# A change to a kernel

A Trainium2 kernel in raw Bass. Each change is traced through the code before it is run; then its result is given, and at the end why.

## The inputs

From the reference program:

~~~python
D_MODEL = 1024
BATCH = 1
SEQ = 2048
DEPTH = 1
D_MIX = D_MODEL
HG_HEADS = 4
HG_DK = 128
HG_DV = 128
HG_WIDTH = HG_HEADS * HG_DV
HG_CHUNK = 64
AT_HEADS = 8
AT_HEAD_DIM = 64
AT_WIDTH = AT_HEADS * AT_HEAD_DIM
DILATED_PATTERNS = ((128, 1), (512, 4), (2048, 16))
ATT_BLOCK = 128
ROPE_THETA = 10000.0
NORM_EPS = 1e-6
IN_SPLITS = (HG_HEADS * HG_DK, HG_HEADS * HG_DK, HG_WIDTH, HG_WIDTH,
             AT_WIDTH, AT_WIDTH, AT_WIDTH, AT_WIDTH)
IN_COLS = sum(IN_SPLITS)
kernel_name = "hgrn2_dilated_attn_parallel_hybrid"
_drawn_inputs = setup_inputs
def setup_inputs(seed: int = 0) -> dict:
    key = jax.random.key(seed)
    ks = jax.random.split(key, 8)
    x = jax.random.normal(ks[0], (BATCH, SEQ, D_MODEL), jnp.float32)
    norm_w = 1.0 + 0.02 * jax.random.normal(ks[1], (DEPTH, D_MODEL), jnp.float32)
    w_in = jax.random.normal(ks[2], (DEPTH, D_MODEL, IN_COLS), jnp.float32) * D_MODEL ** -0.5
    hgrn_lb_logits = 0.5 * jax.random.normal(ks[3], (DEPTH + 1, HG_HEADS * HG_DK), jnp.float32)
    hg_norm_w = 1.0 + 0.02 * jax.random.normal(ks[4], (DEPTH, HG_HEADS * HG_DV), jnp.float32)
    w_out = jax.random.normal(ks[5], (DEPTH, D_MIX, D_MODEL), jnp.float32) * D_MIX ** -0.5
    final_norm_w = 1.0 + 0.02 * jax.random.normal(ks[6], (D_MODEL,), jnp.float32)
    return {"x": x, "norm_w": norm_w, "w_in": w_in, "hgrn_lb_logits": hgrn_lb_logits,
            "hg_norm_w": hg_norm_w, "w_out": w_out, "final_norm_w": final_norm_w}
def setup_inputs(seed=0):
    import zlib
    import numpy as np
    out = dict(_drawn_inputs(seed))
    spreads = {}
    factors = {'norm_w': 4.613, 'hgrn_lb_logits': 2.71, 'hg_norm_w': 7.514, 'final_norm_w': 2.738}
    for name, (base, spread) in spreads.items():
        noise = np.random.default_rng([zlib.crc32(name.encode()), seed]).standard_normal(out[name].shape)
        drawn = base * np.exp(spread * noise) if base else spread * noise
        out[name] = __import__('jax').numpy.asarray(drawn.astype(out[name].dtype))
    for name, factor in factors.items():
        out[name] = (out[name] * factor).astype(out[name].dtype)
    return out
~~~

## The kernel

This version passes the check below. Parts that the changes do not touch are left out, as marked.

~~~python
import itertools
from contextlib import ExitStack
import numpy as np
import concourse.bass as bass
from concourse import mybir
F32 = mybir.dt.float32
F32R = mybir.dt.float32r
I32 = mybir.dt.int32
ALU = mybir.AluOpType
ACT = mybir.ActivationFunctionType
P = 128
SEQ, D = 2048, 1024
# ... lines 13 to 16 left out
AT_BLOCKS = AT_UNITS * 4
AT_TILES = AT_UNITS * 16
HG_PIECES = 4 * (2 * HG_UNITS + 3)
# ... lines 20 to 26 left out
PLAIN = 4
KEPT = 2
PAIRS = (TILES - PLAIN) // 2
BLOCKS_OF_PAIR = 7
PRODUCTS = 7
MX_SLOTS = 4
BLOCKS = 4
# ... lines 34 to 52 left out
        tiles = [("T", u, tile + i) for i in range(HG_TILES[u][b])]
# ... lines 54 to 79 left out
def filler_parts():
# ... lines 81 to 85 left out
    return [(kind, n, part) for kind, n in groups for part in range(PARTS)]
# ... lines 87 to 95 left out
def far_runs(tile):
    runs, kk, many = [], 0, tile // CH % BLOCKS + 1
    while kk < many:
        run = min(many - kk, FAR_SLOTS - far_slot(tile, kk) % FAR_SLOTS)
# ... lines 100 to 104 left out
def build(nc, x, w_groups, w_units, w_out, norm_w, gate_g, lb_logits, final_w, rope, near_mask, far_mask, tri_masks, out):
# ... lines 106 to 111 left out
    with ExitStack() as ctx:
# ... lines 113 to 115 left out
        def sem(name):
            return ctx.enter_context(nc.semaphore(name))
# ... lines 118 to 131 left out
        class Room:
            def __init__(self):
                self.at = 0
            def take(self, *shape):
# ... lines 136 to 141 left out
                elif len(shape) == 3:
# ... lines 143 to 222 left out
        T_RAW = (W_AT + 4096, W_AT, W_AT + 6144, W_AT + 2048)
        t_raw = [at(f"t_raw{i}", a, [4, 512]) for i, a in enumerate(T_RAW)]
# ... lines 225 to 243 left out
        def level_cols(l, i):
            first = (0, 256, 0, 256, 384)[l] + 64 * i
            return slice(first, first + 64)
# ... lines 247 to 256 left out
        x_landed0, x_landed1, xsq_done = sem("x_landed0"), sem("x_landed1"), sem("xsq_done")
        rstd_done, xn_done, xT_done = sem("rstd_done"), sem("xn_done"), sem("xT_done")
        un_done, uhi_done, ulo_done = sem("un_done"), sem("uhi_done"), sem("ulo_done")
        w_landed0, w_landed1, hi_done = sem("w_landed0"), sem("w_landed1"), sem("hi_done")
        lo_done, vz_ready, sig_done = sem("lo_done"), sem("vz_ready"), sem("sig_done")
        gate_done, gated, vg_stored0 = sem("gate_done"), sem("gated"), sem("vg_stored0")
        vg_stored1, q_ready, f_ready = sem("vg_stored1"), sem("q_ready"), sem("f_ready")
        sq_done, f_read, q_read = sem("sq_done"), sem("f_read"), sem("q_read")
        fk_ready, lev_ready, lev_mm = sem("fk_ready"), sem("lev_ready"), sem("lev_mm")
        lev_read, kt_mm, kt_read = sem("lev_read"), sem("kt_mm"), sem("kt_read")
        u_mm, st_ready, o_mm = sem("u_mm"), sem("st_ready"), sem("o_mm")
        osq_done, rs_done, out_done0 = sem("osq_done"), sem("rs_done"), sem("out_done0")
        out_done1, vg_loaded0, vg_loaded1 = sem("out_done1"), sem("vg_loaded0"), sem("vg_loaded1")
        out_stored0, out_stored1, cur_ready = sem("out_stored0"), sem("out_stored1"), sem("cur_ready")
        passed_sp, passed_dve, passed_pool = sem("passed_sp"), sem("passed_dve"), sem("passed_pool")
        lb_cur = sem("lb_cur")
        rs_half, dve_step, pool_step = sem("rs_half"), sem("dve_step"), sem("pool_step")
        a_ready, b_ready, z_ready = sem("a_ready"), sem("b_ready"), sem("z_ready")
        a_read, b_read, th_done = sem("a_read"), sem("b_read"), sem("th_done")
        z_done, roped, qk_hi = sem("z_done"), sem("roped"), sem("qk_hi")
        qk_lo, tab_landed = sem("qk_lo"), sem("tab_landed")
        ks_landed = [sem(f"ks_landed{h}") for h in range(2)]
        qd_landed = [sem(f"qd_landed{h}") for h in range(2)]
        mask_landed, s_ready, s_taken = sem("mask_landed"), sem("s_ready"), sem("s_taken")
        e_done, pt_mm, pt_near_far1 = sem("e_done"), sem("pt_mm"), sem("pt_near_far1")
        pt_far0, pv_mm, o_read = sem("pt_far0"), sem("pv_mm"), sem("o_read")
        nv_landed = [sem(f"nv_landed{s}") for s in range(NEAR_SLOTS)]
        fv_landed = [sem(f"fv_landed{s}") for s in range(2)]
        stat_stored, stat_landed, diff_done = sem("stat_stored"), sem("stat_landed"), sem("diff_done")
        exp_comb, wts_ready, wt_mm = sem("exp_comb"), sem("wts_ready"), sem("wt_mm")
        wt_read, comb_added, comb_done = sem("wt_read"), sem("comb_added"), sem("comb_done")
        comb_stored, wt_stored, wide_landed = sem("comb_stored"), sem("wt_stored"), sem("wide_landed")
        weighed, sin_done, k_first, k_second = sem("weighed"), sem("sin_done"), sem("k_first"), sem("k_second")
        wo_landed = [sem(f"wo_landed{s}") for s in range(8)]
        wo_hi_done, wo_lo_pool, wo_lo_dve = sem("wo_hi_done"), sem("wo_lo_pool"), sem("wo_lo_dve")
        fw_landed, mT_mm, mhi_done = sem("fw_landed"), sem("mT_mm"), sem("mhi_done")
# ... lines 293 to 299 stand in the diff
        xr_landed = [sem(f"xr_landed{i}") for i in range(MX_SLOTS)]
        mx_landed = [sem(f"mx_landed{i}") for i in range(MX_SLOTS)]
        at_landed = [sem(f"at_landed{i}") for i in range(AT_SLOTS)]
        x_landed = [x_landed0, x_landed1, sem("x_landed2"), sem("x_landed3")]
        w_landed = [w_landed0, w_landed1]
        w_first = [sem("w_first2"), sem("w_first3")]
        vg_stored = [vg_stored0, vg_stored1]
        vg_loaded = [vg_loaded0, vg_loaded1]
        out_stored = [out_stored0, out_stored1]
        fill = filler_parts()
        AHEAD = 12
        def fillers(tile, first, many):
            at_ = AHEAD + 6 * tile + first
            return fill[at_:at_ + many]
        def dst_of(piece):
            if piece < HG_PIECES:
                n, i = divmod(piece, 4)
                s = n % 2 if n <= 2 * HG_UNITS + 1 else 0
                return w_hi[s][:, 2 * i:2 * i + 2, :], w_lo[s][:, 2 * i:2 * i + 2, :], stage[piece % 2][:, :, :]
            if piece < HG_PIECES + 2:
                kind, half = 2, piece - HG_PIECES
            else:
                kind, half = divmod((piece - HG_PIECES - 2) % 6, 2)
            st_ = stage[piece % 2][:, :, :].rearrange("p a b -> p (a b)").rearrange("p (k c) -> p k c", k=4)
            rows = slice(4 * half, 4 * half + 4)
            if kind == 2:
                return z_hi[:, rows, :], z_lo[:, rows, :], st_
            cols = slice(P * kind, P * kind + P)
            return w_hi[1][:, rows, cols], w_lo[1][:, rows, cols], st_
        def gather_keys(queue, n, heads=(0, 1)):
            cols = slice((n % BLOCKS) * BT, (n % BLOCKS + 1) * BT)
            for h in heads:
                for z in range(2):
                    queue.dma_start(ks[h][64 * z:64 * z + 64, cols].bitcast(F32),
                                    turned[z][64 + 32 * h:96 + 32 * h, :, :].bitcast(F32)).then_inc(ks_landed[h], 16)
        def first_raw(i):
# ... lines 336 to 342 left out
        def unit_pieces(v):
            first = HG_PIECES + 2 + 6 * (v - 1)
            return range(first, first + 6)
# ... lines 346 to 348 left out
        def _(sp):
# ... lines 350 to 398 left out
            for kind, u, i in HG_STEPS:
# ... lines 400 to 402 left out
                elif kind == "G":
                    load_piece(2 * u + 2, i)
                elif kind == "H":
                    load_piece(2 * u + 3, i)
                elif kind == "Z":
# ... lines 408 to 414 left out
                elif kind == "T":
# ... lines 416 to 440 left out
            def load_far(T):
                v, t = divmod(T, TILES)
                for kk, many in far_runs(T):
                    z = far_slot(T, kk) % FAR_SLOTS
                    src = v_dram[v // 2, kk * BT:(kk + many) * BT, (v % 2) * P:(v % 2 + 1) * P]
                    sp.dma_start(far_v[:, z:z + many, :], src.rearrange("(k m c) n -> c m k n", c=CH, m=P)[T % CH])\
# ... lines 447 to 557 left out
            def load_inputs(t):
                after(mT_mm, t - PLAIN + 1)
                load_mixed(t)
                after(mlo_done, t - PLAIN + 1)
# ... lines 562 to 569 left out
            load_inputs(PLAIN)
            load_inputs(PLAIN + 1)
            load_rows(PLAIN)
            load_rows(PLAIN + 1)
            load_inputs(PLAIN + 2)
            store(0)
            load_inputs(PLAIN + 3)
            store(1)
            store(2)
            load_rows(PLAIN + 2)
# ... lines 580 to 582 left out
            load_rows(PLAIN + 3)
            for p in range(2, PAIRS):
                first = PLAIN + 2 * p
# ... lines 586 to 588 left out
                after(comb_stored, 16 * (AT_BLOCKS - 3 + first // CH))
                for t in (first, first + 1):
# ... lines 591 to 593 left out
                for t in (first, first + 1):
                    load_attended(t)
                for t in (first, first + 1):
                    store(t - MX_SLOTS)
                for t in (first, first + 1):
# ... lines 599 to 604 left out
        def _(pe):
# ... lines 606 to 640 left out
            def idle_transposes(many):
                for _ in range(many):
# ... lines 643 to 671 left out
            def scan_block(u, b, beside):
# ... lines 673 to 678 left out
                for l, (ka, qa) in enumerate(level_ops):
                    for c in range(CH):
                        later = qa[:, c * P:(c + 1) * P].rearrange("p (n s h) -> p n s h", s=2, h=4 << l)[:, :, 1, :] if 0 < l < COMPACT else None
                        for z in range(1 if l >= COMPACT else 2):
# ... lines 683 to 685 left out
                            elif l < COMPACT:
# ... lines 687 to 714 left out
            for at_, (kind, u, b) in enumerate(HG_STEPS):
# ... lines 716 to 719 left out
                elif kind == "M":
# ... lines 721 to 726 left out
                elif kind == "O":
                    read_out(u, b)
                elif kind == "T" and (kind, u, b) not in started:
                    run(value_tile(u, b))
            def filler_matmuls(kind, n, part):
                v, b = divmod(n, BLOCKS)
                bk = bank[filler_bank(kind, n)]
                if part == 0:
# ... lines 735 to 740 left out
                    elif kind == "B":
# ... lines 742 to 757 left out
                k = part
# ... lines 759 to 761 left out
                if k == KT_N - 1:
                    last.then_inc({"A": a_ready, "B": b_ready, "Z": z_ready}[kind], 1)
                yield last
            def filler(kind, n, part):
                for _ in filler_matmuls(kind, n, part):
                    pass
            def output_matmuls(t, half, k):
                if k == 0:
# ... lines 770 to 775 left out
                    elif t == 1:
                        pe.wait_ge(hsum_done, half + 1)
                    elif t == 2:
# ... lines 779 to 790 left out
            def between(T, first, many):
                if T <= AT_TILES - 4:
                    return itertools.chain.from_iterable(filler_matmuls(*f) for f in fillers(T, first, many))
                at_ = 6 * (T - (AT_TILES - 3)) + first - 2
                return itertools.chain.from_iterable(output_matmuls(*f) for f in out_fill[max(at_, 0):at_ + many])
            def mixed_transposes(t):
# ... lines 797 to 799 left out
                elif t == 1:
                    pe.wait_ge(z_done, AT_BLOCKS)
                elif t < 4:
# ... lines 803 to 810 left out
            for kind in "AB":
                for part in range(PARTS):
                    filler(kind, 0, part)
            for t in range(TILES):
                run(phase1_tile(DENSE + 1, t, "dense"))
            for kind, n, part in fill[0:AHEAD]:
                filler(kind, n, part)
# ... lines 818 to 953 left out
            def pair_transposes(p):
                first = PLAIN + 2 * p
                for t in (first, first + 1):
                    pe.wait_ge(mx_landed[t % MX_SLOTS], 16 * (t // MX_SLOTS + 1))
                if p == 0:
                    pe.wait_ge(mlo_done, PLAIN)
# ... lines 960 to 962 left out
                for t in (first, first + 1):
# ... lines 964 to 977 left out
            def pair_products(p):
# ... lines 979 to 981 left out
                if p == 0:
                    pe.wait_ge(hsum_done, 2 * PLAIN - 2)
                elif p == 1:
                    pe.wait_ge(hsum_done, 2 * PLAIN)
# ... lines 986 to 1010 left out
            for t in range(1, PLAIN):
                if t + 1 < PLAIN:
                    mixed_transposes(t + 1)
                for half in range(1 if t == 1 else 0, 2):
                    if t == PLAIN - 1 and half == 1:
# ... lines 1016 to 1022 left out
        def _(act):
            def split_hi(n, i, slot):
                if not (isinstance(n, int) and n == 0):
                    act.wait_ge(w_landed[i % 2], n * 32 + 16 * (i // 2))
                elif i < 2:
# ... lines 1028 to 1067 left out
            for kind, u, b in HG_STEPS:
# ... lines 1069 to 1072 left out
                elif kind == "W":
# ... lines 1074 to 1076 left out
                elif kind == "P":
# ... lines 1078 to 1080 left out
                elif kind == "K":
# ... lines 1082 to 1086 left out
                elif kind == "M":
# ... lines 1088 to 1090 left out
                elif kind == "O":
# ... lines 1092 to 1098 left out
                elif kind == "T":
# ... lines 1100 to 1136 left out
                act.wait_ge(pv_mm, T)
                nc.scalar.copy(pT[2][:, 0:g + 1, :].rearrange("p a b -> p (a b)"), bank[4][:, 0:P * (g + 1)]).then_inc(pt_near_far1, 1)
            def take_output(T):
                n, j = divmod(T, CH)
                act.wait_ge(pv_mm, T + 2 if j == 0 else T + 1)
                if T == 0:
                    act.wait_ge(vg_stored[0], (DENSE + 2) * 128)
                    act.wait_ge(vg_stored[1], (DENSE + 2) * 128)
                act.wait_ge(weighed, 2 * n)
                half = 2 * P * (T % 2)
                nc.scalar.copy(o_nf[:, :, j * P:(j + 1) * P], bank[6][:, half:half + 2 * P].rearrange("p (f t) -> p f t", f=2)).then_inc(o_read, 1)
            def exp_differences(n):
                act.wait_ge(diff_done, n + 1)
                nc.scalar.activation(ea[:, :, :], ea[:, :, :], ACT.Exp)
                nc.scalar.activation(eb[:, :, :], eb[:, :, :], ACT.Exp).then_inc(exp_comb, 1)
            def load_out_weights(j):
                act.wait_ge(z_ready, AT_BLOCKS - 3 + j // 4)
                rows = slice(2 * (j % 4), 2 * (j % 4) + 2)
                nc.scalar.dma_start(wo_raw[j // 4][:, rows, :], w_out[j // 4, :, rows, :]).then_inc(wo_landed[j], 16)
            def load_quarter(i):
                k_half, n_half = ((0, 0), (1, 1), (0, 1), (1, 0))[i]
                nc.scalar.dma_start(t_raw[i][:, :, :], w_out[n_half, :, 4 * k_half:4 * k_half + 4, :]).then_inc(t_landed[i], 16)
            def out_weights_hi(j):
                act.wait_ge(wo_landed[j], 16)
                rows = slice(2 * (j % 4), 2 * (j % 4) + 2)
                nc.scalar.copy(wo_hi[j // 4][:, rows, :], wo_raw[j // 4][:, rows, :]).then_inc(wo_hi_done, 1)
            def mixed_hi(t):
                act.wait_ge(at_landed[t % AT_SLOTS], 16 * (t // AT_SLOTS + 1))
                if t >= 2:
                    act.wait_ge(y_ready, 2 * (t - 1))
                nc.scalar.copy(mT_hi[t % 2][:, 4:8, :], at_in[t % AT_SLOTS][:, :, :])
                act.wait_ge(mT_mm, t + 1)
                nc.scalar.copy(mT_hi[t % 2][:, 0:4, :].rearrange("p a b -> p (a b)"), turn_bank(t)[:, :]).then_inc(mhi_done, 1)
            for T in range(AT_TILES + 1):
                n, i = divmod(T, CH)
# ... lines 1172 to 1177 stand in the diff
                    gather_keys(nc.scalar, n + 1, (0,))
                if T < AT_TILES:
                    exps(T, 0)
                if T >= 1:
                    take_far1(T - 1)
                if T < AT_TILES:
                    exps(T, 1)
                if n in (AT_BLOCKS - 3, AT_BLOCKS - 2):
                    load_out_weights(4 * (n - AT_BLOCKS + 3) + i)
                if 1 <= n < AT_BLOCKS and i == weights_step(n) - 1:
                    exp_differences(n - 1)
                if i == 1 and n + 1 < AT_BLOCKS:
                    queries_keys_hi(n + 1)
                if i == 2 and g != 3:
                    act.wait_ge(qk_lo, n + 2)
                    gather_keys(nc.scalar, n + 1, (0,))
                if T == AT_TILES - 3:
                    mixed_hi(1)
                if i == (0 if n == AT_BLOCKS - 1 else 2) and T < AT_TILES:
                    act.wait_ge(z_ready, n + 1)
                    if 1 <= n < AT_BLOCKS - 1:
                        act.wait_ge(comb_done, n)
                    nc.scalar.activation(gate_of(n), bank[filler_bank("Z", n)][:, :], ACT.Tanh, scale=0.5).then_inc(th_done, 1)
                for z in {0: (T - 1,), 1: (), 2: (T - 2, T - 1), 3: (T - 1,)}[i]:
                    if z >= 0:
                        take_output(z)
                if v + 1 < AT_UNITS and (g, i) in ((1, 3), (2, 0), (3, 2)):
                    z = ((1, 3), (2, 0), (3, 2)).index((g, i))
                    if z < 2:
                        act.wait_ge((a_ready, b_ready)[z], 4 * v + 4)
                    else:
                        act.wait_ge(z_ready, 4 * v + 4)
                    split_unit_hi(unit_pieces(v + 1)[2 * z])
                    split_unit_hi(unit_pieces(v + 1)[2 * z + 1])
                if T == AT_TILES - 4:
# ... lines 1213 to 1221 stand in the diff
                            2 * z + 2 if z < PLAIN else PRODUCTS * ((z - PLAIN) // 2) + 6 + z % 2)
                if z >= 1:
# ... lines 1224 to 1231 stand in the diff
                if name == "A11":
                    act.wait_ge(mT_mm, first + 2)
                    if p >= 1:
                        act.wait_ge(product_done, PRODUCTS * (p - 1) + 1)
                    src = turn_bank(first)[:, :].rearrange("p (a b) -> p a b", a=4)
                elif name in ("A12", "A22"):
                    t = first if name == "A12" else first + 1
                    act.wait_ge(at_landed[t % AT_SLOTS], 16 * (t // AT_SLOTS + 1))
                    if p >= 1:
                        act.wait_ge(product_done, PRODUCTS * (p - 1) + {"A12": 4, "A22": 7}[name])
                    elif name == "A22":
                        act.wait_ge(y_ready, 2 * PLAIN)
                    src = at_in[t % AT_SLOTS][:, :, :]
                else:
                    if name in ("S1", "S2"):
                        act.wait_ge(sum_made, 2 * p + {"S1": 1, "S2": 2}[name])
                    else:
                        act.wait_ge(diff_made, 2 * p + {"S3": 1, "S4": 2}[name])
                    src = parts[name][2][:, :, :]
                nc.scalar.copy(parts[name][0][:, :, :], src).then_inc(part_hi, 1)
            mixed_hi(2)
            square(0)
# ... lines 1254 to 1266 stand in the diff
                more = p + 1 < PAIRS
                if more:
                    half_hi(p + 1, "A11")
                act.wait_ge(product_done, PRODUCTS * p + 2)
                if p >= 1:
                    act.wait_ge(taken, PRODUCTS * (p - 1) + 5)
                else:
                    act.wait_ge(fin_stored[0], 16)
                nc.scalar.copy(p5_copy, pair_banks(p)[2][:, :]).then_inc(p5_kept, 1)
                if more:
                    for name in ("S1", "S2", "A12", "S3"):
                        half_hi(p + 1, name)
                square(PLAIN + 2 * p)
                if more:
                    half_hi(p + 1, "S4")
                square(PLAIN + 2 * p + 1)
                if more:
                    half_hi(p + 1, "A22")
        @block.gpsimd
        def _(pool):
            def split_lo(n, i, slot):
                pool.wait_ge(hi_done, n * 4 + (i + 1))
                raw = first_raw(i) if isinstance(n, int) and n == 0 else stage[i % 2][:, :, :]
                nc.gpsimd.tensor_tensor(w_lo[slot][:, 2 * i:2 * i + 2, :], raw,
                                        w_hi[slot][:, 2 * i:2 * i + 2, :].bitcast(F32), ALU.subtract)\
                    .then_inc(lo_done, 1)
            def split_unit_lo(piece):
                hi, lo, raw = dst_of(piece)
                pool.wait_ge(hi_done, piece + 1)
                nc.gpsimd.tensor_tensor(lo, raw, hi.bitcast(F32), ALU.subtract).then_inc(lo_done, 1)
            def phase1_tile(U, t, beside):
                z = vg_tile[t % 2][:, P:GC]
                if not (isinstance(U, int) and U >= HG_UNITS):
                    pool.wait_ge(sig_done, U * 16 + (t + 1))
                    nc.gpsimd.tensor_tensor(z, z, sg_tile[t % 2][:, :], ALU.mult).then_inc(gate_done, 1)
# ... lines 1302 to 1330 left out
            for kind, u, b in HG_STEPS:
# ... lines 1332 to 1335 left out
                elif kind == "V":
                    split_lo(2 * u + 2, b, 0)
                elif kind == "W":
                    split_lo(2 * u + 3, b, 1)
                elif kind == "K":
# ... lines 1341 to 1349 left out
                elif kind == "O":
# ... lines 1351 to 1359 left out
                elif kind == "T":
# ... lines 1361 to 1365 left out
            def keys_first(n, pieces):
                pool.wait_ge(lo_done, pieces)
                if n == AT_BLOCKS - 1:
                    pool.wait_ge(wo_lo_pool, 1)
                if n >= 3:
                    pool.wait_ge(comb_done, n - 2)
                if n >= 2:
                    pool.wait_ge(wts_ready, n - 1)
                pool.wait_ge(sin_done, n + 1)
                nc.gpsimd.tensor_tensor(r1[64:128, :].rearrange("p (c m) -> p c m", c=CH), classes(t1[64:128, :]), classes(t3[64:128, :]),
                                        ALU.subtract).then_inc(k_first, 1)
            def keys_second(n):
                pool.wait_ge(b_read, n + 1)
                pool.wait_ge(k_first, n + 1)
                nc.gpsimd.tensor_tensor(t3[64:128, :].rearrange("p (c m) -> p c m", c=CH), classes(t1[64:128, :]), classes(t2[64:128, :]),
                                        ALU.add).then_inc(k_second, 1)
                pool.wait_ge(k_second, n + 1)
            def combine(n):
                pool.wait_ge(wide_landed, 32 * (n + 1))
                pool.wait_ge(o_read, 4 * (n + 1))
                nc.gpsimd.tensor_tensor(wide[:, 0, :], wide[:, 0, :], o_nf[:, 0, :], ALU.mult).then_inc(weighed, 1)
                far = wide[:, 1, :].rearrange("p (m c) -> p m c", c=CH)
                nc.gpsimd.tensor_tensor(far, far, o_nf[:, 1, :].rearrange("p (c m) -> p m c", c=CH), ALU.mult).then_inc(weighed, 1)
                pool.wait_ge(weighed, 2 * n + 2)
                nc.gpsimd.tensor_tensor(wide[:, 0, :], wide[:, 0, :], wide[:, 1, :], ALU.add).then_inc(comb_added, 1)
                pool.wait_ge(z_done, n + 1)
                pool.wait_ge(comb_added, n + 1)
                nc.gpsimd.tensor_tensor(wide[:, 0, :], wide[:, 0, :], gate_of(n), ALU.mult).then_inc(comb_done, 1)
            keys_first(0, HG_PIECES)
            keys_second(0)
            split_unit_lo(HG_PIECES)
            split_unit_lo(HG_PIECES + 1)
            split = HG_PIECES + 2
            def out_weights_lo(j):
                pool.wait_ge(wo_hi_done, j + 1)
# ... lines 1401 to 1414 stand in the diff
                if v + 1 < AT_UNITS and (g, i) in ((2, 0), (2, 1), (3, 3)):
                    z = ((2, 0), (2, 1), (3, 3)).index((g, i))
                    if z == 1:
                        keys_second(n + 1)
                    split_unit_lo(unit_pieces(v + 1)[2 * z])
                    split_unit_lo(unit_pieces(v + 1)[2 * z + 1])
                    split += 2
                if i == 0 and n + 1 < AT_BLOCKS:
                    keys_first(n + 1, split)
                if i == 1 and n + 1 < AT_BLOCKS and not (v + 1 < AT_UNITS and g == 2):
                    keys_second(n + 1)
                if i == weights_step(n) and n >= 1:
                    combine(n - 1)
                for j in {AT_TILES - 10: (0,), AT_TILES - 7: (2,), AT_TILES - 6: (4,), AT_TILES - 4: (6,)}.get(T, ()):
                    out_weights_lo(j)
            nc.gpsimd.memset(o_half[:, :], -0.5).then_inc(pool_step, 1)
            own += 1
            def inverse_rms(t):
                nonlocal own
                pool.wait_ge(hsq_done, t + 1)
                nc.gpsimd.tensor_scalar(ms_f[:, t:t + 1], ms_f[:, t:t + 1], 1.0 / D, EPS, ALU.mult, ALU.add).then_inc(pool_step, 1)
                own += 1
                pool.wait_ge(pool_step, own)
                nc.gpsimd.tensor_tensor(rs_f[:, t:t + 1], ms_f[:, t:t + 1], o_half[:, :], ALU.pow).then_inc(frs_done, 1)
            def difference(p, name):
                t = PLAIN + 2 * p + (1 if name == "S3" else 0)
                pool.wait_ge(sum_made, 2 * p + 2)
                if p >= 1:
                    pool.wait_ge(product_done, PRODUCTS * (p - 1) + {"S3": 5, "S4": 6}[name])
                else:
                    pool.wait_ge(y_ready, 2 * PLAIN - 2)
# ... lines 1446 to 1457 stand in the diff
            combine(AT_BLOCKS - 1)
            for p in range(PAIRS):
                if p + 1 < PAIRS:
                    difference(p + 1, "S3")
                inverse_rms(PLAIN + 2 * p)
                if p + 1 < PAIRS:
                    difference(p + 1, "S4")
                inverse_rms(PLAIN + 2 * p + 1)
        @block.vector
        def _(dve):
            count = [0]
            def tick(ins):
                count[0] += 1
                ins.then_inc(dve_step, 1)
                return count[0]
            def settle(upto=None):
                dve.wait_ge(dve_step, upto or count[0])
            def restart():
                settle()
                dve.sem_clear(dve_step)
                count[0] = 0
            def tt(dst, a_, b_, op=ALU.mult):
                return nc.vector.tensor_tensor(dst, a_, b_, op)
            def low_parts(t):
                dve.wait_ge(uhi_done, t + 1)
                tt(u_lo[:, :, t * P:(t + 1) * P], un[t % 2], u_hi[:, :, t * P:(t + 1) * P].bitcast(F32),
                   ALU.subtract).then_inc(ulo_done, 1)
            dve.wait_ge(const_ready, 17)
            for step in range(TILES + 2):
                t = step - 1
                if step == 2:
                    low_parts(0)
                if 0 <= t < TILES:
                    dve.wait_ge(xT_done, t + 1)
                    if t >= 2:
# ... lines 1493 to 1507 left out
                if step == 2:
# ... lines 1509 to 1511 left out
                    nc.vector.tensor_tensor(lb_in, lb_in, lb_tmp[:, None, :].to_broadcast([P, 2, HG_UNITS]),
                                            ALU.subtract).then_inc(lb_step, 1)
# ... lines 1514 to 1536 left out
            def hg_part():
                for kind, u, b in HG_STEPS:
                    if kind == "N" and u > 0:
                        restart()
                    elif kind == "P":
# ... lines 1542 to 1544 left out
                    elif kind == "L":
# ... lines 1546 to 1615 left out
                    elif kind == "M":
# ... lines 1617 to 1619 left out
                        for l in range(LEVELS):
# ... lines 1621 to 1630 left out
                            elif l < COMPACT:
                                h = 4 << l
                                sel = tri[:, l:l + 1, 0:P // 2].to_broadcast([P, CH, P // 2])
                                into = st.rearrange("p c (n s h) -> p c n s h", s=2, h=h)[:, :, :, 1, :]
                                last = nc.vector.copy_predicated(into, sel.rearrange("p c (n h) -> p c n h", h=h),
                                                                 src.rearrange("p c (n h) -> p c n h", h=h))
                            else:
                                for z in range(2):
                                    into = st.rearrange("p (i z) t -> p z i t", z=2)[:, z]
                                    if l == COMPACT:
                                        tick(nc.vector.tensor_copy(into[0:32, :, 32:64], src[64 * z:64 * z + 32, :, 0:32]))
                                        last = nc.vector.tensor_copy(into[64:96, :, 96:128], src[64 * z + 32:64 * z + 64, :, 32:64])
                                    else:
                                        last = nc.vector.tensor_copy(into[0:64, :, 64:128], src[64 * z:64 * z + 64, :, :])
# ... lines 1645 to 1660 left out
                    elif kind == "Z":
# ... lines 1662 to 1683 left out
            def rope_first(n):
                dve.wait_ge(b_ready, n + 1)
# ... lines 1686 to 1689 left out
                tick(tt(r1[0:64, :], t1[0:64, :], t3[0:64, :], ALU.subtract))
# ... lines 1691 to 1697 left out
            def queries_keys_lo(n):
                dve.wait_ge(qk_hi, n + 1)
                tt(turned[0][:, 1, :], r1[:, :], turned[0][:, 0, :].bitcast(F32), ALU.subtract)
                tt(turned[1][:, 1, :], t3[:, :], turned[1][:, 0, :].bitcast(F32), ALU.subtract).then_inc(qk_lo, 1)
            def lows(T, far):
# ... lines 1703 to 1705 left out
                for h in range(2):
                    first = 2 if j == 0 else 1
                    dve.wait_ge(s_ready, 3 * T + (2 + h if far else first))
# ... lines 1709 to 1722 left out
            def differences(n):
# ... lines 1724 to 1730 left out
                tick(tt(ea[:, :, :], top[:, :, :], near[:, :, 0:2], ALU.subtract))
                tt(eb[:, :, :], top[:, :, :], far[:, :, 0:2], ALU.subtract).then_inc(diff_done, 1)
# ... lines 1733 to 1746 left out
            def take_weights(n):
                dve.wait_ge(wt_mm, n + 1)
                if n >= 1:
                    dve.wait_ge(comb_stored, 16 * n)
                nc.vector.tensor_copy(wide[0:16, 1, 0:P], bank[5][0:16, 0:P]).then_inc(wt_read, 1)
            def out_weights_lo(j):
                dve.wait_ge(wo_hi_done, j + 1)
                rows = slice(2 * (j % 4), 2 * (j % 4) + 2)
                tt(wo_lo[j // 4][:, rows, :], wo_raw[j // 4][:, rows, :], wo_hi[j // 4][:, rows, :].bitcast(F32), ALU.subtract)\
                    .then_inc(wo_lo_dve, 1)
            def mixed_lo(t):
                dve.wait_ge(mhi_done, t + 1)
                tt(mT_lo[t % 2][:, 4:8, :], at_in[t % AT_SLOTS][:, :, :], mT_hi[t % 2][:, 4:8, :].bitcast(F32), ALU.subtract)
                tt(mT_lo[t % 2][:, 0:4, :].rearrange("p a b -> p (a b)"), turn_bank(t)[:, :],
                   mT_hi[t % 2][:, 0:4, :].rearrange("p a b -> p (a b)").bitcast(F32), ALU.subtract).then_inc(mlo_done, 1)
            def residual(z, q):
                dve.wait_ge(y_ready, 2 * z + q + 1)
                dve.wait_ge(xr_landed[z % MX_SLOTS], 16 * (z // MX_SLOTS + 1))
                cols = slice(512 * q, 512 * q + 512)
                tt(sum_of(z)[:, cols], y_bank(z, q)[:, :], xr[z % MX_SLOTS][:, cols], ALU.add).then_inc(hsum_done, 1)
# ... lines 1767 to 1772 left out
            for T in range(AT_TILES):
# ... lines 1774 to 1779 left out
                if i == weights_step(n) and n >= 1:
                    take_weights(n - 1)
                if i == 1 and n + 1 < AT_BLOCKS:
                    rope_second(n + 1)
                if T == AT_TILES - 2:
                    mixed_lo(1)
                if i == 2 and n + 1 < AT_BLOCKS:
                    queries_keys_lo(n + 1)
                if T == AT_TILES - 3:
                    mixed_lo(0)
                if i == (1 if n == AT_BLOCKS - 1 else 3):
                    dve.wait_ge(th_done, n + 1)
                    nc.vector.scalar_tensor_tensor(out=gate_of(n), in0=gate_of(n), scalar=1.0, in1=bank[filler_bank("Z", n)][:, :],
                                                   op0=ALU.add, op1=ALU.mult).then_inc(z_done, 1)
                if i == 0 and n >= 2:
                    dve.wait_ge(stat_stored, 16 * (n - 1))
                lows(T, 0)
                if T >= 1:
                    take_far0(T - 1)
                lows(T, 1)
                if i == weights_step(n) - 1 and n >= 1:
                    differences(n - 1)
                if i == 0 and n + 1 < AT_BLOCKS:
                    rope_first(n + 1)
                if i == weights_step(n) - 1 and n >= 1:
                    mix_weights(n - 1)
                if T == AT_TILES - 2:
                    residual(0, 0)
                for j in {AT_TILES - 9: (1,), AT_TILES - 6: (3,), AT_TILES - 5: (5,), AT_TILES - 3: (7,)}.get(T, ()):
                    out_weights_lo(j)
            take_far0(AT_TILES - 1)
            residual(0, 1)
            def finished(z):
                dve.wait_ge(frs_done, z + 1)
                if z == 0:
                    dve.wait_ge(fw_landed, 16)
# ... lines 1816 to 1824 stand in the diff
            def attended(p, row):
                return at_in[(PLAIN + 2 * p + row) % AT_SLOTS][:, :, :]
            def first_sum(p):
                t = PLAIN + 2 * p + 1
                dve.wait_ge(mT_mm, t + 1)
                dve.wait_ge(at_landed[t % AT_SLOTS], 16 * (t // AT_SLOTS + 1))
                if p >= 1:
                    dve.wait_ge(product_done, PRODUCTS * (p - 1) + 2)
                tt(parts["S1"][2][:, :, :], turned_half(p, 1), attended(p, 1), ALU.add).then_inc(sum_made, 1)
            def second_sum(p):
                dve.wait_ge(sum_made, 2 * p + 1)
                if p >= 1:
                    dve.wait_ge(product_done, PRODUCTS * (p - 1) + 3)
                tt(parts["S2"][2][:, :, :], parts["S1"][2][:, :, :], turned_half(p, 0), ALU.subtract).then_inc(sum_made, 1)
            def half_lo(p, name):
                made = BLOCKS_OF_PAIR * p
                dve.wait_ge(part_hi, made + 1 + ("A11", "S1", "S2", "A12", "S3", "S4", "A22").index(name))
                if name == "S1":
                    dve.wait_ge(sum_made, 2 * p + 2)
                elif name == "S2":
                    dve.wait_ge(diff_made, 2 * p + 2)
                src = {"A11": turned_half(p, 0), "A12": attended(p, 0), "A22": attended(p, 1)}.get(name)
                if src is None:
                    src = parts[name][2][:, :, :]
                tt(parts[name][1][:, :, :], src, parts[name][0][:, :, :].bitcast(F32), ALU.subtract).then_inc(part_lo, 1)
            def take(p, row, half, add, product, order):
                t = PLAIN + 2 * p + row
                dve.wait_ge(product_done, PRODUCTS * p + product)
                if order in (1, 2, 4, 7):
                    dve.wait_ge(xr_landed[t % MX_SLOTS], 16 * (t // MX_SLOTS + 1))
                else:
                    dve.wait_ge(taken, PRODUCTS * p + {3: 1, 5: 4, 6: 2}[order])
                cols = xr[t % MX_SLOTS][:, 512 * half:512 * half + 512]
                tt(cols, add, cols, ALU.add).then_inc(taken, 1)
            def prepared_first(p):
                if p < PAIRS:
                    half_lo(p, "A11")
                    first_sum(p)
            mixed_lo(2)
            for q in range(2):
                residual(1, q)
            differences(AT_BLOCKS - 1)
# ... lines 1867 to 1898 stand in the diff
                    combination_lo(3, 4)
                    prepared_first(p + 1)
                if more:
                    second_sum(p + 1)
                    half_lo(p + 1, "S1")
                take(p, 0, 0, by, 4, 3)
                if more:
                    half_lo(p + 1, "A12")
                take(p, 1, 1, bx, 5, 4)
                dve.wait_ge(p5_kept, p + 1)
                take(p, 1, 1, p5_copy, 5, 5)
                if more:
                    half_lo(p + 1, "S3")
                take(p, 0, 1, bz, 6, 6)
                take(p, 1, 0, bx, 7, 7)
                if more:
                    half_lo(p + 1, "S2")
                    half_lo(p + 1, "S4")
            for z in (TILES - 2, TILES - 1):
                finished(z)
def constants():
    half = HD // 2
    inv = (np.float32(1.0) / np.power(np.float32(10000.0), np.arange(half, dtype=np.float32) / np.float32(half))).astype(np.float32)
    ang = (np.arange(SEQ, dtype=np.float32)[:, None] * inv[None, :]).astype(np.float32)
    rope = np.stack([np.cos(ang), np.sin(ang)], 0).astype(np.float32).reshape(2, BLOCKS, BT, half).transpose(1, 3, 0, 2)
    rope = np.concatenate([rope * np.float32(s) for s in (-(HD ** -0.5), -(HD ** -0.5), 1.0, 1.0)], 1)
    qi = np.arange(P)[:, None]
    dist = qi + P - np.arange(2 * P)[None, :]
    near = np.where((dist >= 0) & (dist <= 128), 0.0, -MASKED).astype(np.float32)
    near = near.reshape(P, 2, 32, CH).transpose(0, 1, 3, 2).reshape(P, 2 * P)
    step = qi + (CH - 1) * P - np.arange(BT)[None, :]
    times = ((step >= 0) & (step <= 128)).astype(np.int64) + ((step >= 0) & (step % 4 == 0))
    far = np.where(times > 0, -np.log(np.maximum(times, 1)), -MASKED).astype(np.float32)
    si, ti = np.arange(P)[:, None], np.arange(P)[None, :]
    tri = [(si // 8 == ti // 8) & (si <= ti)]
# ... lines 1934 to 1938 left out
def kernel(x, norm_w, w_in, hgrn_lb_logits, hg_norm_w, w_out, final_norm_w):
# ... lines 1940 to 1949 left out
    for v in range(AT_UNITS):
# ... lines 1951 to 1953 left out
        if v == 0:
            first = np.concatenate(kinds[:2], 1)
    groups += [tiles_of(w[:, 6, 0:2, :].reshape(D, GC)), tiles_of(first), tiles_of(w[:, 6, 2:4, :].reshape(D, GC))]
# ... lines 1957 to 1978 left out
~~~

## The check

Each version is built for the chip and then run in the instruction-level simulator with its race detector on. The run must end, and the outputs must be finite and agree with the reference within bounds. A version can fail by a data race, a semaphore race, a deadlock, NaN or inf, wrong values, a read of memory that it has not written, or a refusal by the build. The simulator fills memory that was never written with NaN and refuses most reads of bytes that still belong to an earlier tile.

## Change 1, to the kernel above

~~~diff
--- before.py
+++ after.py
@@ -293,7 +293,8 @@
         mlo_done, y_ready, hsum_done = sem("mlo_done"), sem("y_ready"), sem("hsum_done")
         hsq_done, frs_done, fin_done = sem("hsq_done"), sem("frs_done"), sem("fin_done")
         fin_stored = [sem("fin_stored0"), sem("fin_stored1")]
-        t_landed, t_made = [sem(f"t_landed{i}") for i in range(4)], sem("t_made")
+        t_landed = [sem(f"t_landed{i}") for i in range(4)]
+        t_pool, t_dve = sem("t_pool"), sem("t_dve")
         t_hi_done, t_lo_done = sem("t_hi_done"), sem("t_lo_done")
         part_hi, part_lo, sum_made, diff_made = sem("part_hi"), sem("part_lo"), sem("sum_made"), sem("diff_made")
         product_done, taken, p5_kept = sem("product_done"), sem("taken"), sem("p5_kept")
@@ -1172,6 +1173,10 @@
                 v, g = divmod(n, BLOCKS)
                 if T >= 1:
                     take_near(T - 1)
+                if T == AT_TILES:
+                    act.wait_ge(b_ready, AT_BLOCKS)
+                    for part in (0, 2):
+                        load_quarter(part)
                 if i == 3 and g == 3 and n + 1 < AT_BLOCKS:
                     act.wait_ge(s_ready, 3 * T + 3)
                     act.wait_ge(qk_lo, n + 2)
@@ -1213,9 +1218,8 @@
                     mixed_hi(0)
                 if AT_TILES - 10 <= T < AT_TILES - 2:
                     out_weights_hi(T - (AT_TILES - 10))
-            act.wait_ge(b_ready, AT_BLOCKS)
             act.wait_ge(z_ready, AT_BLOCKS)
-            for i in (0, 2, 1, 3):
+            for i in (1, 3):
                 load_quarter(i)
             def square(z):
                 act.wait_ge(taken if z >= PLAIN else hsum_done,
@@ -1224,8 +1228,8 @@
                     act.wait_ge(hsq_done, z)
                 h = sum_of(z)
                 nc.scalar.activation(hsq[:, :], h[:, :], ACT.Square, accum_out=ms_f[:, z:z + 1]).then_inc(hsq_done, 1)
-            def combination_hi(i, made):
-                act.wait_ge(t_made, made)
+            def combination_hi(i, made, many):
+                act.wait_ge(made, many)
                 nc.scalar.copy(t_hi[i][:, :, :], t_raw[i][:, :, :]).then_inc(t_hi_done, 1)
             def half_hi(p, name):
                 first = PLAIN + 2 * p
@@ -1254,13 +1258,13 @@
             exp_differences(AT_BLOCKS - 1)
             mixed_hi(3)
             square(1)
-            combination_hi(0, 1)
-            combination_hi(2, 2)
+            combination_hi(0, t_pool, 1)
+            combination_hi(2, t_dve, 1)
+            combination_hi(1, t_dve, 2)
             square(2)
-            combination_hi(1, 3)
+            combination_hi(3, t_pool, 2)
             for name in ("A11", "S1", "S2", "A12", "S3", "S4"):
                 half_hi(0, name)
-            combination_hi(3, 4)
             square(3)
             half_hi(0, "A22")
             for p in range(PAIRS):
@@ -1401,14 +1405,12 @@
                 rows = slice(2 * (j % 4), 2 * (j % 4) + 2)
                 nc.gpsimd.tensor_tensor(wo_lo[j // 4][:, rows, :], wo_raw[j // 4][:, rows, :], wo_hi[j // 4][:, rows, :].bitcast(F32),
                                         ALU.subtract).then_inc(wo_lo_pool, 1)
-            def combination(into, first, second, made):
+            def combination(into, first, second):
                 for i in (first, second):
                     pool.wait_ge(t_landed[i], 16)
-                if made > 1:
-                    pool.wait_ge(t_made, made - 1)
                 for k in range(4):
                     last = nc.gpsimd.tensor_tensor(t_raw[into][:, k, :], t_raw[first][:, k, :], t_raw[second][:, k, :], ALU.subtract)
-                last.then_inc(t_made, 1)
+                last.then_inc(t_pool, 1)
             for T in range(AT_TILES + 1):
                 n, i = divmod(T, CH)
                 v, g = divmod(n, BLOCKS)
@@ -1446,12 +1448,11 @@
                 nc.gpsimd.tensor_tensor(parts[name][2][:, :, :], at_in[t % AT_SLOTS][:, :, :], parts["S2"][2][:, :, :],
                                         ALU.subtract).then_inc(diff_made, 1)
             inverse_rms(0)
-            combination(0, 2, 0, 1)
+            combination(0, 2, 0)
             inverse_rms(1)
-            combination(2, 1, 2, 2)
-            combination(1, 1, 0, 3)
+            pool.wait_ge(t_dve, 2)
+            combination(3, 3, 1)
             inverse_rms(2)
-            combination(3, 3, 1, 4)
             difference(0, "S3")
             difference(0, "S4")
             inverse_rms(3)
@@ -1816,9 +1817,18 @@
                 h = sum_of(z)
                 nc.vector.scalar_tensor_tensor(out=h[:, :], in0=h[:, :], scalar=rs_f[:, z:z + 1], in1=fw[:, :],
                                                op0=ALU.mult, op1=ALU.mult).then_inc(fin_done, 1)
+            def combination(into, first, second):
+                dve.wait_ge(t_pool, 1)
+                dve.wait_ge(t_landed[1], 16)
+                if into == 1:
+                    dve.wait_ge(t_dve, 1)
+                tt(t_raw[into][:, :, :], t_raw[first][:, :, :], t_raw[second][:, :, :], ALU.subtract).then_inc(t_dve, 1)
             def combination_lo(i, order):
                 dve.wait_ge(t_hi_done, order)
-                dve.wait_ge(t_made, 4 if i == 1 else 3)
+                if i == 0:
+                    dve.wait_ge(t_dve, 2)
+                elif i == 1:
+                    dve.wait_ge(t_pool, 2)
                 tt(t_lo[i][:, :, :], t_raw[i][:, :, :], t_hi[i][:, :, :].bitcast(F32), ALU.subtract).then_inc(t_lo_done, 1)
             def turned_half(p, row):
                 return turn_bank(PLAIN + 2 * p + row)[:, :].rearrange("p (a b) -> p a b", a=4)
@@ -1867,32 +1877,34 @@
             finished(0)
             mixed_lo(3)
             mix_weights(AT_BLOCKS - 1)
+            combination(2, 1, 2)
             residual(2, 0)
+            combination(1, 1, 0)
             finished(1)
             residual(2, 1)
             combination_lo(0, 1)
-            residual(3, 0)
+            combination_lo(1, 3)
             half_lo(0, "A11")
             first_sum(0)
             second_sum(0)
             half_lo(0, "S1")
             half_lo(0, "A12")
+            residual(3, 0)
             finished(2)
-            residual(3, 1)
-            combination_lo(1, 3)
             for name in ("S3", "S2", "S4"):
                 half_lo(0, name)
-            take_weights(AT_BLOCKS - 1)
             for p in range(PAIRS):
                 more = p + 1 < PAIRS
                 bx, by, bz = (bk[:, :] for bk in pair_banks(p))
                 take(p, 0, 0, bx, 1, 1)
+                if p == 0:
+                    residual(PLAIN - 1, 1)
+                    combination_lo(2, 2)
+                    take_weights(AT_BLOCKS - 1)
                 half_lo(p, "A22")
                 for z in ((PLAIN - 1,) if p == 0 else (PLAIN + 2 * p - 2, PLAIN + 2 * p - 1)):
                     finished(z)
-                if p == 0:
-                    combination_lo(2, 2)
-                else:
+                if p >= 1:
                     prepared_first(p + 1)
                 take(p, 0, 1, bx, 3, 2)
                 if p == 0:
~~~

### Trace

1. The diff, in order:
 - Semaphores: `t_made` becomes `t_pool` and `t_dve`. `t_landed` keeps its four members, so the net growth is one semaphore.
 - ACT loop: at `T == AT_TILES`, quarters 0 and 2 load into `t_raw[0]` and `t_raw[2]` (W_AT+4096 and W_AT+6144) after `b_ready`. After the loop only quarters 1 and 3 load.
 - ACT `combination_hi` takes a semaphore and a count. The order becomes 0, 2, 1, square(2), 3, parts, square(3), A22.
 - Pool `combination` increments `t_pool`. Pool keeps combinations 0 and 3.
 - DVE gets combinations 2 and 1, incrementing `t_dve`. `combination_lo` has new waits.
 - DVE tail: `residual(3,0)`, `residual(3,1)`, `combination_lo(1,3)`, `combination_lo(2,2)` and `take_weights(AT_BLOCKS - 1)` all move.

2. Arithmetic of the combinations. The old chain was t0 = t2 − t0, t2 = t1 − t2, t1 = t1 − t0(new), t3 = t3 − t1(new).
 - In the new chain Pool runs `combination(0, 2, 0)`, DVE runs `combination(2, 1, 2)` and `combination(1, 1, 0)`, and Pool runs `combination(3, 3, 1)`.
 - Each operand is the same version as before, provided the waits hold. The values are unchanged.

3. Does DVE read quarter 2 before it lands? DVE waits only for `t_landed[1]` and `t_pool` 1.
 - `t_pool` 1 comes from Pool after it waited 16 on both `t_landed[2]` and `t_landed[0]`, and after it read `t_raw[2]`. That orders the landing and also the overwrite of `t_raw[2]`.
 - The increment sits on the last of four Pool instructions. The Trainium skill's GPSIMD page says completion needs all eight cores, and each core takes its own share in order, so k=0..2 are finished too.

4. `combination(1, 1, 0)` overwrites `t_raw[1]`, which `combination(2, 1, 2)` read. It waits `t_dve` 1. Its input `t_raw[0]` is covered by `t_pool` 1.
 - Pool's `combination(3, 3, 1)` reads `t_raw[1]` after `pool.wait_ge(t_dve, 2)` and waits for landings 3 and 1.
 - Each new semaphore has one incrementing engine, with values 1 and 2. No wait can be met by a foreign increment.

5. ACT hi copies: index 0 waits `t_pool` 1, index 2 waits `t_dve` 1, index 1 waits `t_dve` 2, index 3 waits `t_pool` 2. `t_hi_done` becomes 1, 2, 3, 4 for 0, 2, 1, 3.
 - The lo calls use (0,1), (1,3), (2,2), (3,4), which all match.

6. Could a lo step overwrite a raw quarter still in use, if `t_lo` shares its bytes? The layout of `t_lo` is left out.
 - For i=0 the last raw reader is DVE combination 1, and the wait is `t_dve` 2.
 - For i=1 it is Pool combination 3, and the wait is `t_pool` 2.
 - For i=2 no combination reads it after its own write, and `t_hi_done` 2 follows `t_dve` 1.
 - For i=3, `t_hi_done` 4 follows `t_pool` 2. All four are covered.

7. Early loads over the weight area. Do the Z weights still live under quarters 0 and 2?
 - ACT at T = AT_TILES−4 has n = AT_BLOCKS−1 and i = 0, and there executes `act.wait_ge(z_ready, n + 1)`, that is AT_BLOCKS.
 - That wait stands ahead of the new loads in the same queue. `b_ready` AT_BLOCKS is waited explicitly. Both the B and Z readers are done whichever part of the area is theirs.
 - The rest of the layout is left out. The loads pass only the last `take_far1` and `take_output`.

8. Deadlock check for the front of the tail.
 - DVE `combination(2, 1, 2)` needs Pool past `inverse_rms(0)`: `hsq_done` 1, from square(0), which needs `hsum_done` 2, given by residual(0,·) earlier.
 - Pool then needs `hsq_done` 2: square(1) needs `hsum_done` 4, given by residual(1,·), also earlier on DVE.
 - ACT waits `t_dve` 2 before square(2). DVE reaches that value after residual(2,0), which needs only `y_ready` 5.
 - DVE `combination_lo(1, 3)` needs `t_pool` 2. Pool there needs `t_dve` 2 and the landings, with no later DVE work. No ring forms.

9. Parts. `half_lo` A11 waits `part_hi` 1, and ACT reaches it after square(2) (`hsum_done` 6, from residual(2,1)) and hi(3).
 - `first_sum` and `second_sum` give `sum_made` 1 and 2. ACT S1, S2 and A12 give `part_hi` 2, 3, 4.
 - DVE A12 waits 4. Then residual(3,0) gives `hsum_done` 7.
 - `finished(2)` needs `frs_done` 3; Pool gives it after combination 3 and `hsq_done` 3.
 - S3 and S4 differences need `sum_made` 2 and `y_ready` 6; `part_hi` reaches 6 before ACT stops at square(3).

10. residual(3,1) now follows `take(p, 0, 0, bx, 1, 1)`. Does product 1 need it?
 - PE for p == 0 waits `hsum_done` 2·4−2 = 6. For p == 1 it waits 8. Six is reached at residual(2,1).
 - ACT's square(3) waits 8, and only A22 is behind it. DVE's A22 lo comes after residual(3,1), and it was already after product 1. Pool's `inverse_rms(3)` waits on square(3), after both differences.
 - The rows for the take are `load_rows(PLAIN)`, issued by SP before store(0).
 - PE lines 986 to 1010 are left out, and so is whether a later wait asks for more.

11. `take_weights(AT_BLOCKS - 1)` is also past product 1. Its reader chain is `wide_landed`, then Pool's `combine(AT_BLOCKS - 1)`, behind `inverse_rms(3)`.
 - Is the last block needed early? SP waits `comb_stored` at AT_BLOCKS−3+first//4. That reaches AT_BLOCKS only at first = 12, several pairs later.
 - Bank 5's next PE writer and its wait on `wt_read` are left out. No printed line shows a product writing it before the copy.

12. Operands: DVE `tt` on [128, 4, 512] SBUF tiles with full partitions is legal. The two inputs start in one quadrant. `combination_lo(2, 2)` now precedes `take_weights`; they touch different bytes. Besides the waits of steps 8 and 9, moving hi(1) and hi(3) earlier matters for `t_hi` bytes shared with others, whose layout is left out.

13. Weighing: the printed counts agree, and no cycle or unordered access appears. The riskiest new access is DVE overwriting `t_raw[2]`, closed by `dve.wait_ge(t_pool, 1)`. The remaining risk is a left-out PE wait or bank reuse around the delayed residual and bank 5 read. A pass is forecast.

Verdict before the run: it passes the check (chance of passing: 75 in 100).

### Result

The version passed the check. It also gave the right result on a Trainium2 chip.

## Why change 1 passed

A near version deadlocked:

~~~text
DeadlockException: Deadlock detected!
simulate(): machine quiescent with 9 timeline(s) still parked — deadlock:
  Core 0: ACT is stuck at I-12964 (DMACopy, kernel.py:334): qk_lo (Sem164) is 16 and must be >= 18. Everything found on this core that adds to it has run; DVE I-17881 (TensorTensor, kernel.py:1481) is the last in program order.
  Core 0: DVE is stuck at I-18021 (TensorTensor, kernel.py:1481): mhi_done (Sem213) is 2 and must be >= 3. ACT I-12979 (TensorCopy, kernel.py:1170) would add 1, but comes 10 instructions after I-12964, where ACT is stuck; 1 more instruction would add to it.
[cut]
~~~

From that version to this one:

~~~diff
--- before.py
+++ after.py
@@ -1176,6 +1176,6 @@
                 if T == AT_TILES:
                     act.wait_ge(b_ready, AT_BLOCKS)
-                    for i in (0, 2):
-                        load_quarter(i)
+                    for part in (0, 2):
+                        load_quarter(part)
                 if i == 3 and g == 3 and n + 1 < AT_BLOCKS:
                     act.wait_ge(s_ready, 3 * T + 3)
~~~

The easiest place to break is the added block in the ACT loop at `T == AT_TILES`. There `n, i = divmod(T, CH)` gives n = 16 (AT_BLOCKS) and i = 0, and later tests in the same trip still read `i`. The new loop uses its own name, `for part in (0, 2):`, so `i` stays 0. Then `if i == 2 and g != 3:` is false and `take_output` runs only for T−1.

The near version wrote `for i in (0, 2):`. A Python loop variable outlives its loop, so `i` left it as 2. With g = 16 % 4 = 0, ACT met `act.wait_ge(qk_lo, n + 2)`, which is 18. `queries_keys_lo` runs for at most n + 1 = 15, so `qk_lo` ends at 16. This is the message's "is 16 and must be >= 18". ACT never reached `mixed_hi(2)`, so DVE stood at `mixed_lo(2)` with `mhi_done` 2 of 3. The deciding rule comes from the code, and the message confirms it.

The redistributed combinations hold as well. `dve.wait_ge(t_pool, 1)` follows Pool's waits on landings 0 and 2 and its read of `t_raw[2]`. `t_dve` 2 gates Pool's last combination and `combination_lo(0, 1)`, and `t_pool` 2 gates `combination_lo(1, 3)`.

The trace in hindsight. The forecast was right. Steps 2 to 6 decided it by closing the combination chain, its counts and the lo waits. Step 7 examined the added loads only for the memory under them and never asked whether the loop variable changes `i`, the one risk that the near run exposes.

Step 8 is false in "needs only `y_ready` 5": `residual(2, 0)` also waits for `xr_landed[2]` to reach 16. Step 10's "only A22 is behind it" holds only for the preparation of pair 0: the whole of ACT's `for p in range(PAIRS)` loop also stands behind `square(3)`.

Steps 6, 7 and 12 left layouts open, and steps 10 and 11 left PE waits and the next writer of bank 5 open, because those lines are left out. The pass settles these doubts for the simulator; the chip result was also right.

To carry over. When a block is inserted inside a Python loop that builds the program, check that its loop variables do not rebind a name which later tests of the same trip read, and run the last trip by hand with the value left behind.
